# A change to a kernel

A Trainium2 kernel in raw Bass. Each change is traced through the code before it is run; then its result is given, and at the end why.

## The inputs

From the reference program:

~~~python
D_MODEL = 1024
BATCH = 1
SEQ = 256
DEPTH = 2
N_HEADS = 16
HEAD_DIM = D_MODEL // N_HEADS
Q_BLOCK = 128
POOL_WINDOWS = (2, 4, 8, 16)
N_POOL_GROUPS = len(POOL_WINDOWS)
POOL_CH = D_MODEL // N_POOL_GROUPS
N_EXPERTS = 32
N_EXPERT_GROUPS = 4
EXPERTS_PER_GROUP = N_EXPERTS // N_EXPERT_GROUPS
TOPK_GROUPS = 1
TOP_K = 2
D_FF_EXPERT = D_MODEL // 2
EXPERT_BLOCK = 256
N_MIXERS = 2
N_ATTN = (DEPTH + 1) // 2
N_POOL = DEPTH // 2
RMS_EPS = 1e-6
N_EVEN = (DEPTH + 1) // 2
N_ODD = DEPTH // 2
M_WIDTH = D_MODEL // 2
M_HEADS = 4
M_HEAD_DIM = M_WIDTH // M_HEADS
M_CONV = 4
QKV_BLOCK = 4
M_CHUNK = 64
S_WIDTH = D_MODEL // 2
S_GROUP = 16
S_GROUPS = S_WIDTH // S_GROUP
S_STATE = 64
DT_MIN = 1e-3
DT_MAX = 1e-1
IN_EVEN = 2 * M_WIDTH + S_WIDTH
MIX_EVEN = M_WIDTH + S_WIDTH
H_EXPAND = 128
H_HEADS = D_MODEL // H_EXPAND
H_WIDTH = H_HEADS * H_EXPAND
H_CHUNK = 64
IN_ODD = 4 * H_WIDTH
D_FF = -(-8 * D_MODEL // (3 * 256)) * 256
EPS = 1e-6
_drawn_inputs = setup_inputs
def setup_inputs(seed=0):
    out = dict(first_inputs(seed))
    for name, value in second_inputs(seed + 1).items():
        if name != "x":
            out[name + "_2"] = value
    return out
def setup_inputs(seed=0):
    import zlib
    import numpy as np
    out = dict(_drawn_inputs(seed))
    spreads = {}
    factors = {'ab_conv_b_2': 4.808,
     'ab_a_re_2': 200.0,
     'ab_b_glu_2': 27.221,
     'c_lb_raw_2': 7.749,
     'ab_a_im_2': 31.6,
     'ab_log_dt_2': 34.472,
     'ab_b_re_2': 43.696,
     'ab_b_im_2': 43.944,
     'ab_c_re_2': 43.12,
     'ab_c_im_2': 44.504}
    for name, (base, spread) in spreads.items():
        noise = np.random.default_rng([zlib.crc32(name.encode()), seed]).standard_normal(out[name].shape)
        drawn = base * np.exp(spread * noise) if base else spread * noise
        out[name] = __import__('jax').numpy.asarray(drawn.astype(out[name].dtype))
    for name, factor in factors.items():
        out[name] = (out[name] * factor).astype(out[name].dtype)
    return out
~~~

## The kernel

This version passes the check below. Parts that the changes do not touch are left out, as marked.

~~~python
from contextlib import ExitStack
import numpy as np
import concourse.bass as bass
from concourse import mybir
ALU = mybir.AluOpType
ACT = mybir.ActivationFunctionType
F32 = mybir.dt.float32
I32 = mybir.dt.int32
U32 = mybir.dt.uint32
AX = mybir.AxisListType
P = 128
D = 1024
S = 256
TT = S // P
KD = D // P
N_HEADS, HEAD_DIM = 16, 64
WINDOWS = (2, 4, 8, 16)
N_EXPERTS, N_GROUPS, D_FF = 32, 4, 512
GROUP = N_EXPERTS // N_GROUPS
SLOTS = 32
QUAD = P // SLOTS
FIRST_QUADS = N_EXPERTS // QUAD
# ... lines 23 to 26 left out
BLOCKS = QUADS + 1
# ... lines 28 to 33 left out
EPS = 1e-6
# ... lines 35 to 37 left out
BAND = P + max(WINDOWS)
# ... lines 39 to 46 left out
def shape_constants():
    p = np.arange(P)[:, None]
    c = np.arange(P)[None, :]
    parts = {
# ... lines 51 to 54 left out
        "before": (p < c),
        "mask_ts": np.where(c > p, NEG, 0.0),
# ... lines 57 to 62 stand in the diff
        "bits_chunk": ((p // H_CHUNK == c // H_CHUNK) & (p <= c)),
    }
    at, where = 0, {}
# ... lines 66 to 68 left out
    return np.concatenate([np.asarray(a, np.float32) for a in parts.values()], 1), where
CONSTANTS, CONSTANT_AT = shape_constants()
# ... lines 71 to 75 left out
class Chain:
    def __init__(self, eng, sem):
        self.eng, self.sem, self.n = eng, sem, 0
# ... lines 79 to 83 left out
class WeightRing:
    def __init__(self, buffer, landed, used):
        self.buffer, self.landed, self.used = buffer, landed, used
        self.units = []
        self.landed_at = []
        self.slots = []
        self.free_at = []
        self.newest = [-1] * RING
        self.total = [0] * RING
        self.next = 0
    def add(self, key, source, k, n, loads=1, slot=None):
# ... lines 95 to 104 left out
    def take(self, pe, key):
        n = self.next
        self.next += 1
        want, _, k, m = self.units[n]
        assert want == key, (want, key)
        pe.wait_ge(self.landed[self.slots[n]], self.landed_at[n])
        return self.view(n, k, m)
def columns(w, c0, n):
    return w[:, c0:c0 + n].rearrange("(k p) n -> p k n", p=P)
def build_program(nc, A, out):
    with ExitStack() as ctx:
        def sb(name, shape, dt=F32):
            return ctx.enter_context(nc.sbuf_tensor(name, shape, dt))
        def sem(name):
            return ctx.enter_context(nc.semaphore(name))
# ... lines 120 to 122 left out
        xn = sb("xn", [P, TT, D])
        hT = sb("hT", [P, KD, S])
        arena = sb("arena", [P, 17 * 1024])
        cols = sb("cols", [P, 3 * P])
        mod = sb("mod", [P, 2, 6, KD])
        gain = sb("gain", [P, 2, 2, KD])
        gates = sb("gates", [P, 2, D])
        small = sb("small", [P, 64])
        ps = ctx.enter_context(nc.psum_tensor("ps", [P, 8, 512], F32))
        def const(name, rows=P):
            at, n = CONSTANT_AT[name]
            return consts[0:rows, at:at + n]
        ident, ones = const("ident"), const("ones")
        col_at, n = {}, 0
        for name, rows in VECTORS:
# ... lines 138 to 145 left out
        def col(name, i, n=1):
            return cols[:, col_at[name] + i:col_at[name] + i + n]
        LOW, TABLES = 7040, 15232
        def carve(start=0, limit=TABLES):
            at = [start]
            def take(*shape, dt=F32):
                n = int(np.prod(shape))
                v = arena[:, at[0]:at[0] + n]
                at[0] += n
                assert at[0] <= limit, at
                if dt is not F32:
                    v = v.bitcast(dt)
                names = "abcd"[:len(shape)]
                return v.rearrange(f"p ({' '.join(names)}) -> p {' '.join(names)}",
                                   **dict(zip(names, shape))) if len(shape) > 1 else v
            return take
        weights_landed = [sem(f"weights_landed{i}") for i in range(RING)]
        weights_used = sem("weights_used")
        stage_done = sem("stage_done")
        dve_step, pool_step = sem("dve_step"), sem("pool_step")
        ring = WeightRing(ring_buffer, weights_landed, weights_used)
        chain = {}
        uses = {"norm": 0, "turned norm": 0, "normed residual": 0}
        programs = {"pe": [], "act": [], "dve": [], "pool": []}
        stream = []
        def stage(pe=None, act=None, dve=None, pool=None):
            for name, f in (("pe", pe), ("act", act), ("dve", dve), ("pool", pool)):
                programs[name].append(f)
# ... lines 174 to 180 left out
        def release(pe):
            pe.drain().then_inc(weights_used, 1)
        def stream_units(first, last):
            def f(sp):
                for n in range(first, last):
                    _, source, k, m = ring.units[n]
# ... lines 187 to 193 left out
        take = carve()
        vector_rows = take(3, P)
        def load_vectors(eng, names):
            for name, rows in names:
                a = A[name]
                flat = a.rearrange(" ".join("abcd"[:len(a.shape)]) + " -> (" + " ".join("abcd"[:len(a.shape)]) + ")")
                at = col_at[name]
# ... lines 201 to 229 left out
        take = carve(TABLES, 17 * 1024)
# ... lines 231 to 233 left out
        take = carve(LOW, TABLES)
        cosT, sinT = take(S_PAIRS, S), take(S_PAIRS, S)
        take = carve(LOW)
        pool_row, pool_w, pool_gain = take(D), take(KD, 256), take(D)
        take = carve(14720)
        router, router_bias = take(KD, N_EXPERTS), take(N_EXPERTS)
# ... lines 240 to 382 left out
        c_spread, mod_summed, mod_rows_copied, mod_turned, mod_ready, gates_ready = (
            sem(f"cond_{n}") for n in ("c_spread", "mod_summed", "mod_rows_copied", "mod_turned", "mod_ready", "gates_ready"))
        WIDE = P // 4
        take = carve()
# ... lines 387 to 408 left out
        def condition_turn(pe, count, n0, n1):
            pe.wait_ge(mod_rows_copied, count)
            for j in range(4):
                ins = pe.matmul(ps[:, COND, 12 * j:12 * j + n1 - n0], mod_rows[:, j * P:(j + 1) * P],
                                const("chunk_rows")[:, n0:n1], start=True, stop=True)
            if n1 == 12:
                for j in range(4):
                    ins = pe.matmul(ps[:, COND, 64 + 4 * j:64 + 4 * (j + 1)], mod_rows.rearrange("q (p k) -> q k p", k=4)[:, j, :],
                                    const("chunk_rows")[:, 6:10], start=True, stop=True)
            ins.then_inc(mod_turned, 1)
        def condition_rows(dve, count):
            dve.wait_ge(mod_summed, count)
            dve.tensor_copy(mod_rows, ps[:, COND, :]).then_inc(mod_rows_copied, 1)
        def condition_finish(dve, count, layer, n0, n1):
            v = chain["dve"]
            def by_row(a):
                return a.rearrange("p (n j) -> p n j", j=4)
            flat = mod[:, layer].rearrange("p i k -> p (i k)")
            dve.wait_ge(mod_turned, count)
            v(dve.tensor_tensor(by_row(flat)[:, n0:n1, :],
                                ps[:, COND, 0:48].rearrange("p (j n) -> p n j", j=4)[:, 0:n1 - n0, :],
                                by_row(col("ada_b", 48 * layer, 48))[:, n0:n1, :], ALU.add))
            if n1 == 12:
                v(dve.tensor_tensor(by_row(flat[:, 24:40]), ps[:, COND, 64:80].rearrange("p (j n) -> p n j", j=4),
                                    by_row(ada_b_by4[:, layer, :]), ALU.add))
            if n0 == 0:
                ins = dve.scalar_tensor_tensor(out=gain[:, layer, 0, :], in0=mod[:, layer, 1, :], scalar=1.0,
                                               in1=col("norm_mix_g", 8 * layer, 8), op0=ALU.add, op1=ALU.mult)
            if n1 == 12:
                ins = dve.scalar_tensor_tensor(out=gain[:, layer, 1, :], in0=mod[:, layer, 4, :], scalar=1.0,
                                               in1=ffn_g_by4[:, layer, :], op0=ALU.add, op1=ALU.mult)
            ins.then_inc(mod_ready, 1)
            dve.wait_ge(mod_ready, count)
        def gate_row(pe, layer, g, bank):
            for k in range(KD):
                ins = pe.matmul(ps[:, bank + k // 4, (k % 4) * P:(k % 4 + 1) * P],
                                mod[:, layer, 3 * g + 2, k:k + 1].to_broadcast([P, P]), ident,
                                start=True, stop=True)
# ... lines 447 to 515 stand in the diff
            stream.append(stream_units(n0, len(ring.units)))
            def pe_(pe):
# ... lines 518 to 537 stand in the diff
        def attention():
# ... lines 539 to 666 left out
            def scores(pe, i):
# ... lines 668 to 671 left out
                for j in range(2):
                    rows = slice(64 * j, 64 * j + 64)
# ... lines 674 to 680 left out
            def weigh(pe, i):
# ... lines 682 to 689 left out
                ins.then_inc(turned, 1)
# ... lines 691 to 702 left out
            out_ready = sem("attn_out_ready")
            x_at = new_x()
            out_scratch = qkT[:, 0:8, :].rearrange("p n s -> p (n s)").rearrange("p (t d) -> p t d", t=TT)
            def heads_pe(pe):
                for i in range(N + 3):
# ... lines 708 to 714 left out
                        condition(pe, 1, i // 4, i % 4, i == 0, i == 11)
# ... lines 716 to 731 stand in the diff
                    keys = (qt + 1) * P
                    act.wait_ge(biased, i + 1)
                    if i >= 2:
                        act.wait_ge(turned, i - 1)
# ... lines 736 to 742 stand in the diff
                        qt, pair = divmod(i, 8)
# ... lines 744 to 751 left out
                    if 1 <= i <= N:
# ... lines 753 to 759 left out
                        ins.then_inc(normed, 1)
                    if 2 <= i < N + 2:
                        m = i - 2
                        n = 2 * (m // 8 + 1) * P
                        dve.wait_ge(turned, m + 1)
# ... lines 765 to 767 left out
                    if 3 <= i:
                        m = i - 3
                        qt, pair = divmod(m, 8)
                        dve.wait_ge(mixed, m + 1)
# ... lines 772 to 788 stand in the diff
        quad_w = const("bands")[:, 768:816].rearrange("p (n c e) -> p n c e", n=3, c=4)
        w_if = const("bands")[:, 816:912].rearrange("p (k n) -> p k n", k=12)
# ... lines 791 to 794 left out
        more_landed = [sem(f"more_landed{i}") for i in range(RING)]
# ... lines 796 to 806 stand in the diff
            top_in_group = take(TT, N_GROUPS, 8)
# ... lines 808 to 827 left out
            pick, pick_w, part, part2 = take(TT, P), take(TT, P), take(TT, P), take(TT, P)
            pick_wT = take(TT, P)
            xgT = take(KD, P)
            silu_g, prod = take(512), take(512)
            prodT = take(4, P)
            y = take(D)
# ... lines 834 to 839 stand in the diff
            pick_wT_b = spare[:, 512:768].rearrange("p (t c) -> p t c", t=TT)
            ended = y[:, 0:MORE * N_EXPERTS].rearrange("p (m e) -> p m e", m=MORE)
# ... lines 842 to 871 stand in the diff
                pe.wait_ge(member_ready, r0)
                pe.matmul(ps[:, 1, 0:32], const("before"), member[:, 0, :], start=True, stop=True)
# ... lines 874 to 876 left out
                pe.matmul(ps[:, 1, 64:96], ones, member[:, 1, :], start=False, stop=True).then_inc(ranked, 1)
            def route_dve(dve):
                v = chain["dve"]
# ... lines 880 to 885 stand in the diff
                v(dve.tensor_tensor(sel, scores, router_bias.unsqueeze(1).to_broadcast([P, TT, N_EXPERTS]), ALU.add))
# ... lines 887 to 922 left out
            count = ps[:, 1, 64:96]
# ... lines 924 to 1056 left out
            BXA, BXB, BG, BU = 4, 5, 6, 7
# ... lines 1058 to 1081 left out
            def quads_pe(pe):
# ... lines 1083 to 1115 left out
                def down(i, phase, tokens, banks, freed=weights_used, one=None):
                    halves = [w.rearrange("p (k n) -> p k n", k=2) for h in range(2) for w in unit(i, 8 + 2 * phase + h, freed or one or weights_used)]
                    for half, bank in enumerate(banks):
                        for k in range(2):
                            for j in range(QUAD):
# ... lines 1121 to 1126 left out
                                if freed is not None and half == k == 1 and (j == 1 or j == 3 and phase == 0):
                                    ins.then_inc(freed, 1)
# ... lines 1129 to 1134 stand in the diff
                            ins = pe.matmul(ps[:, 2 * half + t, :], weights[:, t, :], values[:, half * 512:(half + 1) * 512],
                                            start=opens, stop=False, skip_group_check=True)
# ... lines 1137 to 1139 left out
                def quad(i, b, opens=False, overflow=False):
                    freed = more_used if overflow else weights_used
                    pe.wait_ge(weighted, j0 + b + 1)
                    pe.wait_ge(xa_taken, j0 + b + 1)
                    turn_weights(BXA)
                    pe.wait_ge(xb_taken, j0 + b + 1)
                    pe.wait_ge(y_taken, 2 * b + (2 * j0 + 2))
                    up(i, 0, 0, xgT, BG, g_ready, freed)
# ... lines 1148 to 1153 stand in the diff
                    pe.wait_ge(prod_done, i0 + b + 1)
                    turn_prod(BG, prod)
# ... lines 1156 to 1159 left out
                def wide_quad(i, b):
                    pe.wait_ge(weighted, j0 + b + 1)
                    pe.wait_ge(xa_taken, j0 + b + 1)
                    turn_weights(BXA)
                    pe.wait_ge(xb_taken, j0 + b + 1)
                    pe.wait_ge(y_taken, 2 * b + (2 * j0 + 2))
                    up(i, 0, 0, xgT, BG, g_ready, None)
                    pe.wait_ge(w_copied, i0 + b + 1)
                    pe.wait_ge(picked, j0 + b + 2)
                    gather(pe)
                    pe.wait_ge(weighted, j0 + b + 2)
                    turn_weights(BU)
                    up(i, 0, 1, xgT, BG, g_ready, None)
                    pe.wait_ge(xa_taken, j0 + b + 2)
                    up(i, 0, 0, xgT_b, BXA, g_ready)
                    pe.wait_ge(xb_taken, j0 + b + 2)
# ... lines 1176 to 1205 left out
            def quads_act(act):
                act.wait_ge(gathered, 2 * j0 + 2)
# ... lines 1208 to 1210 left out
                def take_half(b, to):
                    act.wait_ge(gathered, 2 * b + (2 * j0 + 2))
                    for k in range(4, 8):
                        ins = taken_x(act, to, k, True)
                    ins.then_inc(xb_taken, 1)
                def silu(b, to, bank):
                    act.wait_ge(g_ready, i0 + b + 1)
                    act.activation(to, ps[:, bank, :], ACT.Silu).then_inc(silu_done, 1)
                def quad(i, b, overflow=False):
                    silu(b, silu_g, BG)
                    take_half(b + 1, xgT)
                def wide_quad(b):
                    take_half(b + 1, xgT_b)
# ... lines 1224 to 1230 stand in the diff
                shape = [P, TT, P]
                slot = const("iota").unsqueeze(1).to_broadcast(shape)
                step0 = (4 + 5 * BLOCKS) * layer
                def step(ins, count):
                    ins.then_inc(quad_step, 1)
                    dve.wait_ge(quad_step, step0 + count)
                def build(count, between=None):
                    for n, a in enumerate((part, part2)):
                        step(dve.tensor_tensor(a, slot, dest[:, :, n:n + 1].to_broadcast(shape), ALU.is_equal), count + n + 1)
                    dve.tensor_tensor(pick, part, part2, ALU.add).then_inc(picked, 1)
# ... lines 1241 to 1244 left out
                    dve.tensor_tensor(pick_w, part, part2, ALU.add).then_inc(weighted, 1)
                build(0, gate_dve)
                dve.wait_ge(gathered, 2 * j0 + 1)
# ... lines 1248 to 1253 left out
                def copy_weights(b, to, bank):
                    dve.wait_ge(w_turned, i0 + b + 1)
                    dve.tensor_copy(to, ps[:, bank, 0:2 * P].rearrange("p (t c) -> p t c", t=TT)).then_inc(w_copied, 1)
                def next_pick(b):
                    count = 4 + 5 * b
                    step(dve.tensor_scalar(dest, dest, float(-P), None, ALU.add), count + 1)
                    dve.wait_ge(gathered, 2 * b + (2 * j0 + 2))
# ... lines 1261 to 1267 left out
                def copy_prod(b, to, bank):
                    dve.wait_ge(p_turned, i0 + b + 1)
                    dve.tensor_copy(to, ps[:, bank, :].rearrange("p (f c) -> p f c", f=4)).then_inc(p_copied, 1)
                def take_half(b, to):
                    dve.wait_ge(gathered, 2 * b + (2 * j0 + 1))
# ... lines 1273 to 1291 stand in the diff
                    next_pick(b)
                    take_half(b + 1, xgT_b)
# ... lines 1294 to 1297 left out
                    copy_prod(b, prodT, BG)
                    copy_prod(b + 1, prodT_b, BXA)
# ... lines 1300 to 1329 stand in the diff
                    pool.dma_start(gates[:, 0, :], A["norm_final_g"].partition_broadcast(P)).then_inc(final_gain_loaded, 16)
                    for n, name in enumerate(("ab_wq_2", "ab_wk_2", "ab_wv_2")):
# ... lines 1332 to 1337 left out
        def pool_weights(pool):
# ... lines 1339 to 1344 left out
            row = pool_row.rearrange("p (g e) -> p g e", g=4)
# ... lines 1346 to 1348 left out
        def add_from_psum(dve):
            for t in range(TT):
                for half in range(2):
                    cols_ = slice(512 * half, 512 * half + 512)
# ... lines 1353 to 1366 stand in the diff
                    first, later = const("bands")[:, at:at + BAND], const("bands")[:, at + BAND:at + BAND + P]
# ... lines 1368 to 1373 left out
                for t in range(TT):
                    for g in range(4):
                        pe.wait_ge(*((pooled_act, 2 * (g // 2) + 2) if g % 2 else (pooled_dve, 2 * (g // 2) + 2)))
                        for k in range(2):
                            ins = pe.matmul(ps[:, 2 * (g // 2) + t, (g % 2) * 256:(g % 2 + 1) * 256],
                                            hT[:, 2 * g + k, t * P:(t + 1) * P], pool_w[:, 2 * g + k, :],
# ... lines 1380 to 1393 stand in the diff
                    dve.tensor_scalar(o, i, c, None, ALU.mult).then_inc(pooled_dve, 1)
                for t in range(TT):
                    dve.wait_ge(pool_y, t + 1)
                    for half in range(2):
# ... lines 1398 to 1428 stand in the diff
            ssq, ms, rt, rstd = small[:, 52:56], small[:, 56:58], small[:, 58:60], small[:, 60:62]
            u = TT * n
            if scale_cols is not None:
                turns = uses["turned norm"]
# ... lines 1433 to 1435 left out
            def at(t):
                return 2 * u + each * t + 1
            def turned_to(k, t):
                o = (k % 2) * S + t * P
                return hT[:, k, t * P:(t + 1) * P], ps[:, 4 + k // 2, o:o + P]
            def act_tile(act, t):
                act.wait_ge(ready, base + 2 * t + 2)
                for half in range(2):
                    ins = act.activation(xn[:, t, halves[half]], ps[:, 2 * half + t, :], ACT.Square,
                                         accum_out=ssq[:, 2 * half + t:2 * half + t + 1])
                ins.then_inc(summed, 1)
                act.wait_ge(meaned, at(t))
                act.activation(rt[:, t:t + 1], ms[:, t:t + 1], ACT.Sqrt).then_inc(rooted, 1)
                if scale_cols is None:
                    return
                act.wait_ge(x_ready, x_at + t)
                act.activation(xn[:, t, :], x[:, t, :], ACT.Square, accum_out=ssq[:, t:t + 1]).then_inc(summed, 1)
                act.wait_ge(meaned, at(t) + 1)
                act.activation(rt[:, t:t + 1], ms[:, t:t + 1], ACT.Sqrt).then_inc(rooted, 1)
                for k in (2, 3, 6, 7):
                    act.wait_ge(turned, 2 * (u + t) + k // 4 + 1)
# ... lines 1457 to 1498 left out
            def dve_(dve):
                for t in range(TT):
                    dve_tile(dve, t)
# ... lines 1502 to 1504 left out
            def pe_(pe):
                units = [ring.take(pe, (tag, c)) for c in range(2)]
                for t in range(TT):
                    for c, w in enumerate(units):
                        for k in range(KD):
                            ins = pe.matmul(ps[:, 2 * c + t, :], fT[:, k, t * P:(t + 1) * P], w[:, k, :],
                                            start=(k == 0), stop=(k == KD - 1))
                        ins.then_inc(block_ready, 1)
                        if t == TT - 1:
                            release(pe)
                for t in range(TT):
                    pe_tile(pe, t)
# ... lines 1517 to 1519 left out
        def feed_forward(layer, scale_cols):
            w1, w3, w2 = A["ffn_w1_2"][layer], A["ffn_w3_2"][layer], A["ffn_w2_2"][layer]
            FT = F_FF // P
# ... lines 1523 to 1582 left out
            def dve_(dve):
                for f in range(FT):
                    dve.wait_ge(silu_done, f0 + f + 1)
                    dve.tensor_tensor(aT[:, f, :], silu[:, f % 2, :], ps[:, f % 8, S:2 * S], ALU.mult).then_inc(act_ready, 1)
                dve_after(dve)
# ... lines 1588 to 1837 left out
                def take_y(c):
                    dve.wait_ge(y_ready, c + 1)
                    dve.scalar_tensor_tensor(out=yT[:, c, :], in0=usT[:, c, :], scalar=col("ab_d_2", c),
                                             in1=ps[:, Y, 0:S], op0=ALU.mult, op1=ALU.add).then_inc(y_taken, 1)
# ... lines 1842 to 2313 left out
~~~

## The check

Each version is built for the chip and then run in the instruction-level simulator with its race detector on. The run must end, and the outputs must be finite and agree with the reference within bounds. A version can fail by a data race, a semaphore race, a deadlock, NaN or inf, wrong values, a read of memory that it has not written, or a refusal by the build. The simulator fills memory that was never written with NaN and refuses most reads of bytes that still belong to an earlier tile.

## Change 1, to the kernel above

~~~diff
--- before.py
+++ after.py
@@ -57,6 +57,7 @@
         "mask_st": np.where(p > c, NEG, 0.0),
         "iota": np.broadcast_to(c, (P, P)),
         "bands": pooling_bands(),
+        "fold": (np.arange(32)[None, :] == p % 32),
         "quads": (np.repeat(np.arange(32), 4)[None, :] == p // 4),
         "half": (np.arange(2)[None, :] == p // 64),
         "odd16": (np.arange(2)[None, :] == (p // 16) % 2),
@@ -447,69 +448,77 @@
             ins.then_inc(gates_ready, 1)
         def take_gate_row(act, count, row, bank):
             act.wait_ge(gates_ready, count)
-            act.copy(row.rearrange("p (b n) -> p b n", b=2), ps[:, bank:bank + 2, :])
+            act.copy(row.rearrange("p (b n) -> p b n", b=2), ps[:, bank:bank + 2, :]).then_inc(gates_taken, 1)
         s5_copied = sem("s5_copied")
         s5_loads, s5_act, s5_args, s5_first, s5_pe_turn, s5_columns, s5_second, s5_pe_wide, s5_matrices = s5_parameters()
         norm_signals = [sem(f"norm_{n}") for n in ("summed", "meaned", "rooted", "scaled", "turned")]
-        x_ready, h_act, h_dve = sem("x_ready"), sem("h_act"), sem("h_dve")
+        x_ready, h_act, h_dve, h_first = sem("x_ready"), sem("h_act"), sem("h_dve"), sem("h_first")
         uses["x"] = 0
         def new_x():
             uses["x"] += TT
             return uses["x"] - TT + 1
-        def norm_steps(scale_cols, shift_cols=None, turn=True, by4=False, x_at=None):
-            summed, meaned, rooted, scaled, turned = norm_signals
-            u, turns = uses["norm"], uses["turned norm"]
-            uses["norm"] += 1
-            uses["turned norm"] += turn
-            ssq, ms, rt, rstd = small[:, 0:2], small[:, 2:4], small[:, 4:6], small[:, 6:8]
-            def act_sums(act):
-                for t in range(TT):
-                    if x_at is not None:
-                        act.wait_ge(x_ready, x_at + t)
-                    act.activation(xn[:, t, :], x[:, t, :], ACT.Square, accum_out=ssq[:, t:t + 1]).then_inc(summed, 1)
-                act.wait_ge(meaned, u + 1)
-                act.activation(rt, ms, ACT.Sqrt).then_inc(rooted, 1)
-            def act_out(act):
-                for k in (2, 3, 6, 7):
-                    act.wait_ge(turned, 4 * turns + k // 2 + 1)
-                    o, i = hT[:, k, :], ps[:, k // 2, (k % 2) * S:(k % 2 + 1) * S]
-                    act.activation(o, i, ACT.Identity, scale=scale_cols[:, k:k + 1],
-                                   bias=shift_cols[:, k:k + 1] if shift_cols is not None else 0.0).then_inc(h_act, 1)
-            def dve_scale(dve):
-                v = chain["dve"]
-                dve.wait_ge(summed, TT * (u + 1))
-                dve.tensor_scalar(ms, ssq, 1.0 / D, EPS, ALU.mult, ALU.add).then_inc(meaned, 1)
-                dve.wait_ge(rooted, u + 1)
-                v(dve.reciprocal(rstd, rt))
-                for t in range(TT):
-                    o, i = xn[:, t, :], x[:, t, :]
-                    if by4:
-                        o = o.rearrange("q (h k p) -> q h p k", h=2, k=4)
-                        i = i.rearrange("q (h p k) -> q h p k", h=2, k=4)
-                    dve.tensor_scalar(o, i, rstd[:, t:t + 1], None, ALU.mult).then_inc(scaled, 1)
-            def dve_out(dve):
-                for k in (0, 1, 4, 5):
-                    dve.wait_ge(turned, 4 * turns + k // 2 + 1)
-                    o, i = hT[:, k, :], ps[:, k // 2, (k % 2) * S:(k % 2 + 1) * S]
-                    if shift_cols is not None:
-                        ins = dve.tensor_scalar(o, i, scale_cols[:, k:k + 1], shift_cols[:, k:k + 1], ALU.mult, ALU.add)
+        class norm_steps:
+            def __init__(self, scale_cols=None, shift_cols=None, turn=True, by4=False, x_at=None, bank=4):
+                self.scale_cols, self.shift_cols, self.by4, self.x_at, self.bank = scale_cols, shift_cols, by4, x_at, bank
+                self.u, self.turns = TT * uses["norm"], 4 * uses["turned norm"]
+                uses["norm"] += 1
+                uses["turned norm"] += turn
+            def column(self, n, t):
+                return small[:, TT * n + t:TT * n + t + 1]
+            BY_ACT, BY_DVE = (2, 3, 6, 7), (0, 1, 4, 5)
+            def turned_to(self, k, t):
+                on_dve = k in self.BY_DVE
+                at = (self.BY_DVE if on_dve else self.BY_ACT).index(k) * P
+                return hT[:, k, t * P:(t + 1) * P], ps[:, self.bank + 2 * t + on_dve, at:at + P]
+            def act_square(self, act, t):
+                if self.x_at is not None:
+                    act.wait_ge(x_ready, self.x_at + t)
+                act.activation(xn[:, t, :], x[:, t, :], ACT.Square, accum_out=self.column(0, t)).then_inc(norm_signals[0], 1)
+            def act_root(self, act, t):
+                act.wait_ge(norm_signals[1], self.u + t + 1)
+                act.activation(self.column(2, t), self.column(1, t), ACT.Sqrt).then_inc(norm_signals[2], 1)
+            def act_out(self, act, t):
+                act.wait_ge(norm_signals[4], self.turns + 2 * t + 1)
+                for k in self.BY_ACT:
+                    o, i = self.turned_to(k, t)
+                    act.activation(o, i, ACT.Identity, scale=self.scale_cols[:, k:k + 1],
+                                   bias=self.shift_cols[:, k:k + 1] if self.shift_cols is not None else 0.0)\
+                        .then_inc(h_act if t else h_first, 1)
+            def dve_root(self, dve, t):
+                dve.wait_ge(norm_signals[0], self.u + t + 1)
+                dve.tensor_scalar(self.column(1, t), self.column(0, t), 1.0 / D, EPS, ALU.mult, ALU.add).then_inc(norm_signals[1], 1)
+                dve.wait_ge(norm_signals[2], self.u + t + 1)
+                chain["dve"](dve.reciprocal(self.column(3, t), self.column(2, t)))
+            def dve_scale(self, dve, t):
+                self.dve_root(dve, t)
+                o, i = xn[:, t, :], x[:, t, :]
+                if self.by4:
+                    o = o.rearrange("q (h k p) -> q h p k", h=2, k=4)
+                    i = i.rearrange("q (h p k) -> q h p k", h=2, k=4)
+                dve.tensor_scalar(o, i, self.column(3, t), None, ALU.mult).then_inc(norm_signals[3], 1)
+            def dve_out(self, dve, t):
+                dve.wait_ge(norm_signals[4], self.turns + 2 * t + 2)
+                for k in self.BY_DVE:
+                    o, i = self.turned_to(k, t)
+                    c = self.scale_cols[:, k:k + 1]
+                    if self.shift_cols is not None:
+                        ins = dve.tensor_scalar(o, i, c, self.shift_cols[:, k:k + 1], ALU.mult, ALU.add)
                     else:
-                        ins = dve.tensor_scalar(o, i, scale_cols[:, k:k + 1], None, ALU.mult)
-                    ins.then_inc(h_dve, 1)
-            def pe_turn(pe):
-                pe.wait_ge(scaled, TT * (u + 1))
-                for k in range(KD):
-                    for t in range(TT):
-                        ins = pe.transpose(ps[:, k // 2, (k % 2) * S + t * P:(k % 2) * S + (t + 1) * P],
-                                           xn[:, t, k * P:(k + 1) * P], ident)
-                    if k % 2:
-                        ins.then_inc(turned, 1)
-            return act_sums, act_out, dve_scale, dve_out, pe_turn
+                        ins = dve.tensor_scalar(o, i, c, None, ALU.mult)
+                    ins.then_inc(h_dve if t else h_first, 1)
+            def pe_turn(self, pe, t):
+                pe.wait_ge(norm_signals[3], self.u + t + 1)
+                for part in (self.BY_ACT, self.BY_DVE):
+                    for k in part:
+                        ins = pe.transpose(self.turned_to(k, t)[1], xn[:, t, k * P:(k + 1) * P], ident)
+                    ins.then_inc(norm_signals[4], 1)
+        def root_ready(act):
+            act.activation(small[:, 63:64], ones[:, 0:1], ACT.Sqrt)
         def wait_h(eng, turns):
             eng.wait_ge(h_act, 4 * turns)
             eng.wait_ge(h_dve, 4 * turns)
         def first_norm():
-            act_sums, act_out, dve_scale, dve_out, pe_turn = norm_steps(gain[:, 0, 0, :], mod[:, 0, 0, :])
+            norm = norm_steps(gain[:, 0, 0, :], mod[:, 0, 0, :], bank=0)
             n0 = len(ring.units)
             for pair in range(4):
                 add_condition(0, 0, pair)
@@ -518,20 +527,27 @@
                 pe.wait_ge(c_spread, 1)
                 for pair in range(4):
                     if pair == 3:
-                        pe_turn(pe)
+                        for t in range(TT):
+                            norm.pe_turn(pe, t)
                     condition(pe, 0, 0, pair, pair == 0, pair == 3)
                 condition_summed(pe)
                 condition_turn(pe, 1, 0, 4)
             def act_(act):
-                act_sums(act)
+                for t in range(TT):
+                    norm.act_square(act, t)
+                for t in range(TT):
+                    norm.act_root(act, t)
                 act.wait_ge(mod_ready, 1)
-                act_out(act)
+                for t in range(TT):
+                    norm.act_out(act, t)
             def dve_(dve):
                 spread(dve)
-                dve_scale(dve)
+                for t in range(TT):
+                    norm.dve_scale(dve, t)
                 condition_rows(dve, 1)
                 condition_finish(dve, 1, 0, 0, 4)
-                dve_out(dve)
+                for t in range(TT):
+                    norm.dve_out(dve, t)
             stage(pe_, act_, dve_)
         head_norm_signals = [sem("heads_meaned"), sem("heads_rooted")]
         log_sigmoid_signals = [sem("log_sigmoid_exp"), sem("log_sigmoid_ln")]
@@ -716,16 +732,17 @@
                     if i == 12:
                         condition_summed(pe)
                 pe.wait_ge(stored, N)
-                for c in range(2):
-                    w = ring.take(pe, ("attn_out", c))
-                    for t in range(TT):
+                units = [ring.take(pe, ("attn_out", c)) for c in range(2)]
+                for t in range(TT):
+                    for c, w in enumerate(units):
                         for k in range(KD):
                             ins = pe.matmul(ps[:, 2 * c + t, :], oT[:, k, t * P:(t + 1) * P], w[:, k, :],
                                             start=(k == 0), stop=(k == KD - 1))
                         ins.then_inc(out_ready, 1)
-                    release(pe)
-                    if c == 0:
-                        condition_turn(pe, 3, 0, 12)
+                        if t == c == 0:
+                            condition_turn(pe, 3, 0, 12)
+                        if t == TT - 1:
+                            release(pe)
             def heads_act(act):
                 for i in range(N):
                     qt, pair = divmod(i, 8)
@@ -736,7 +753,7 @@
                     for j in range(2):
                         act.activation(probs[:, i % 2, j, 0:keys], ps[:, 2 * (i % 2) + j, 0:keys], ACT.Exp,
                                        scale=0.125, bias=nb[:, i, j:j + 1], accum_out=rs[:, i, j:j + 1]).then_inc(exped, 1)
-            def heads_dve(dve):
+            def heads_dve(dve, after):
                 v = chain["dve"]
                 for i in range(N + 3):
                     if i < N:
@@ -772,17 +789,18 @@
                         dve.tensor_copy(oT[:, pair, qt * P:(qt + 1) * P], ps[:, 6, 0:P]).then_inc(stored, 1)
                     if i == 12:
                         condition_rows(dve, 3)
-                for c in range(2):
-                    if c == 1:
-                        condition_finish(dve, 3, 1, 0, 12)
-                    for t in range(TT):
+                for t in range(TT):
+                    for c in range(2):
                         half = slice(512 * c, 512 * c + 512)
-                        dve.wait_ge(out_ready, 2 * c + t + 1)
+                        dve.wait_ge(out_ready, 2 * t + c + 1)
                         v(dve.tensor_tensor(out_scratch[:, t, half], ps[:, 2 * c + t, :], gates[:, 0, half], ALU.mult))
                         ins = dve.tensor_tensor(x[:, t, half], x[:, t, half], out_scratch[:, t, half], ALU.add)
-                        if c == 1:
-                            ins.then_inc(x_ready, 1)
+                        if t == c == 0:
+                            condition_finish(dve, 3, 1, 0, 12)
+                    ins.then_inc(x_ready, 1)
+                    after(dve, t)
             return heads_pe, heads_act, heads_dve, s5_second, x_at
+        gates_taken, parts_taken = sem("gates_taken"), sem("route_parts_taken")
         route_signals = [sem("route_" + n) for n in (
             "logits_ready", "scores_ready", "member_ready", "ranked", "table_ready")]
         ab_loads = sem("ab_loads")
@@ -796,11 +814,10 @@
         more_used = sem("more_used")
         def experts(layer, lead):
             lead_pe, lead_act, lead_dve, lead_pool, x_at = lead
-            act_sums, act_out, dve_scale, dve_out, pe_turn = norm_steps(
-                gain[:, layer, 1, :], mod[:, layer, 3, :], by4=True, x_at=x_at)
+            norm = norm_steps(gain[:, layer, 1, :], mod[:, layer, 3, :], by4=True, x_at=x_at)
             turns = uses["turned norm"]
             G, H = gain[:, layer, 1, :], mod[:, layer, 3, :]
-            rows = ((2, 0, 1, gates[:, 1, :], 4), (3, 1, 0, pool_row, 6)) if layer == 0 else ((4, 1, 1, gates[:, 1, :], 4),)
+            rows = ((2, 0, 1, gates[:, 1, :]), (3, 1, 0, pool_row)) if layer == 0 else ((4, 1, 1, gates[:, 1, :]),)
             take = carve(0, LOW)
             scores = take(TT, N_EXPERTS)
             sel = take(TT, N_EXPERTS)
@@ -834,6 +851,7 @@
             take = carve(11136) if layer == 0 else None
             xgT_b = gates[:, 0, :].rearrange("p (k c) -> p k c", k=KD)
             y_b, silu_b = gates[:, 0, :], y[:, 0:512]
+            by_part = y[:, 0:S]
             spare = take(768) if layer == 0 else const("bands")[:, 0:768]
             prod_b = y[:, 512:1024]
             prodT_b = spare[:, 0:512].rearrange("p (f c) -> p f c", f=4)
@@ -842,30 +860,39 @@
             placed = y.rearrange("p (m e) -> p m e", m=N_EXPERTS)
             logits_ready, scores_ready, member_ready, ranked, table_ready = route_signals
             r0 = layer + 1
-            def norm_pe(pe):
-                if layer == 0:
-                    pe.wait_ge(mod_ready, 3)
-                for _, of, g, _, bank in rows:
-                    gate_row(pe, of, g, bank)
-                pe_turn(pe)
-            def norm_act(act):
-                act_sums(act)
-                for count, _, _, row, bank in rows:
-                    take_gate_row(act, count, row, bank)
-                act_out(act)
+            def norm_dve(dve, t):
+                if t:
+                    norm.dve_out(dve, 0)
+                norm.dve_scale(dve, t)
+                if t:
+                    norm.dve_out(dve, 1)
+            def gate_rows_pe(pe):
+                for count, of, g, _ in rows:
+                    if count == 3:
+                        pe.wait_ge(mod_ready, 3)
+                    pe.wait_ge(gates_taken, count - 1)
+                    gate_row(pe, of, g, 2)
+            def gate_rows_act(act):
+                for count, _, _, row in rows:
+                    take_gate_row(act, count, row, 2)
             def route_act(act):
-                act.wait_ge(logits_ready, r0)
-                act.activation(scores, ps[:, 0, 0:TT * N_EXPERTS].rearrange("p (t e) -> p t e", t=TT), ACT.Sigmoid)\
+                act.wait_ge(logits_ready, 2 * layer + 2)
+                act.activation(scores, ps[:, 1, 0:TT * N_EXPERTS].rearrange("p (t e) -> p t e", t=TT), ACT.Sigmoid)\
                     .then_inc(scores_ready, 1)
                 if layer == 0:
                     s5_matrices(act)
             def route_pe(pe):
                 pe.wait_ge(router_loaded, 32)
                 wait_h(pe, turns)
-                for t in range(TT):
-                    for k in range(KD):
-                        ins = pe.matmul(ps[:, 0, t * 32:(t + 1) * 32], hT[:, k, t * P:(t + 1) * P], router[:, k, :],
-                                        start=(k == 0), stop=(k == KD - 1))
+                for r in range(2):
+                    for g in range(4):
+                        ins = pe.matmul(ps[32 * g:32 * g + 32, 0, 0:S], router[:, 4 * r + g, :], hT[:, 4 * r + g, :],
+                                        start=(r == 0), stop=(r == 1))
+                ins.then_inc(logits_ready, 1)
+                pe.wait_ge(parts_taken, layer + 1)
+                for t in range(TT):
+                    ins = pe.matmul(ps[:, 1, t * 32:(t + 1) * 32], by_part[:, t * P:(t + 1) * P], const("fold"),
+                                    start=True, stop=True)
                 ins.then_inc(logits_ready, 1)
                 if layer == 0:
                     s5_pe_wide(pe)
@@ -880,6 +907,8 @@
                 iota_e = const("iota")[:, 0:N_EXPERTS]
                 def by_group(a):
                     return a.rearrange("p t (g e) -> p t g e", g=N_GROUPS)
+                dve.wait_ge(logits_ready, 2 * layer + 1)
+                dve.tensor_copy(by_part, ps[:, 0, 0:S]).then_inc(parts_taken, 1)
                 v(dve.memset(group_score, NEG))
                 dve.wait_ge(router_loaded, 32)
                 dve.wait_ge(scores_ready, r0)
@@ -1129,6 +1158,8 @@
                         if phase:
                             ins.then_inc(y_ready, 1)
                 def combine(b, weights, values, opens=False, freed=weights_used):
+                    if opens:
+                        pe.wait_ge(gates_taken, rows[-1][0])
                     for half in range(2):
                         pe.wait_ge(y_taken, 2 * b + (2 * j0 + 3 + half))
                         for t in range(TT):
@@ -1148,6 +1179,8 @@
                     up(i, 0, 1, xgT, BG, g_ready, freed)
                     up(i, 4, 0, xgT, BU, u_ready, freed, one=freed)
                     up(i, 4, 1, xgT, BU, u_ready, freed)
+                    if opens:
+                        gate_rows_pe(pe)
                     pe.wait_ge(w_copied, i0 + b + 1)
                     pe.wait_ge(picked, j0 + b + 2)
                     gather(pe, freed)
@@ -1224,7 +1257,9 @@
                     silu(b, silu_g, BG)
                     silu(b + 1, silu_b, BXA)
                     take_half(b + 2, xgT)
-                quad(0, 0)
+                silu(0, silu_g, BG)
+                gate_rows_act(act)
+                take_half(1, xgT)
                 wide_quad(WIDE_QUAD)
                 each_quad(act, quad, ((silu_done, 1), (xb_taken, 1)))
             def quads_dve(dve):
@@ -1273,19 +1308,21 @@
                     for k in range(4):
                         ins = taken_x(dve, to, k, False)
                     ins.then_inc(xa_taken, 1)
-                def take_y(b, to, banks):
+                def take_y(b, to, banks, first_y=False):
+                    if first_y:
+                        dve.wait_ge(gates_taken, rows[0][0])
                     dve.wait_ge(y_ready, 2 * b + (2 * i0 + 1))
                     dve.tensor_tensor(to[:, 0:512], ps[:, banks[0], :], gates[:, 1, 0:512], ALU.mult).then_inc(y_taken, 1)
                     dve.wait_ge(y_ready, 2 * b + (2 * i0 + 2))
                     dve.tensor_tensor(to[:, 512:1024], ps[:, banks[1], :], gates[:, 1, 512:1024], ALU.mult).then_inc(y_taken, 1)
-                def quad(i, b, overflow=False):
+                def quad(i, b, overflow=False, first=False):
                     dve.wait_ge(combined, j0 + b + 1)
                     copy_weights(b, pick_wT, BXA)
                     next_pick(b)
                     multiply(b, silu_g, BU)
                     take_half(b + 1, xgT)
                     copy_prod(b, prodT, BG)
-                    take_y(b, y, (BU, BG))
+                    take_y(b, y, (BU, BG), first)
                 def wide_quad(b):
                     dve.wait_ge(combined, j0 + b + 1)
                     copy_weights(b, pick_wT, BXA)
@@ -1300,30 +1337,34 @@
                     take_y(b, y, (BU, BG))
                     take_y(b + 1, y_b, (BXB, BXA))
                     take_half(b + 2, xgT)
-                quad(0, 0)
+                quad(0, 0, first=True)
                 wide_quad(WIDE_QUAD)
                 each_quad(dve, quad, ((w_copied, 1), (prod_done, 1), (xa_taken, 1), (p_copied, 1), (y_taken, 2), (picked, 1), (weighted, 1)),
                           steps=5)
             def all_pe(pe):
                 lead_pe(pe)
-                norm_pe(pe)
+                for t in range(TT):
+                    norm.pe_turn(pe, t)
                 route_pe(pe)
                 quads_pe(pe)
             def all_act(act):
                 lead_act(act)
-                norm_act(act)
+                for t in range(TT):
+                    norm.act_square(act, t)
+                    norm.act_root(act, t)
+                for t in range(TT):
+                    norm.act_out(act, t)
                 route_act(act)
                 quads_act(act)
+                root_ready(act)
             def all_dve(dve):
-                lead_dve(dve)
-                dve_scale(dve)
-                dve_out(dve)
+                lead_dve(dve, norm_dve)
                 route_dve(dve)
                 quads_dve(dve)
             def all_pool(pool):
                 if lead_pool is not None:
                     lead_pool(pool)
-                pool.wait_ge(picked, j0 + 1)
+                pool.wait_ge(gates_taken, rows[-1][0])
                 (s5_tables if layer else pool_weights)(pool)
                 if layer:
                     pool.wait_ge(combined, j0 + 1 + WIDE_QUAD + 2)
@@ -1353,14 +1394,13 @@
                     ins = dve.tensor_tensor(x[:, t, cols_], x[:, t, cols_], ps[:, 2 * half + t, :], ALU.add)
                 ins.then_inc(x_ready, 1)
         def pooling():
-            act_sums, _, dve_scale, _, _ = norm_steps(None, turn=False, x_at=new_x())
-            u = uses["norm"]
+            norm = norm_steps(turn=False, x_at=new_x())
             scale_cols = gain[:, 1, 0, :]
             x_at = new_x()
             def channel(k):
                 return hT[:, k, :], ps[:, 4 + k // 2, (k % 2) * S:(k % 2 + 1) * S], scale_cols[:, k:k + 1]
             def pe_(pe):
-                pe.wait_ge(norm_signals[3], TT * u)
+                pe.wait_ge(norm_signals[3], norm.u + TT)
                 for k in range(KD):
                     o = ps[:, 4 + k // 2, (k % 2) * S:(k % 2 + 1) * S]
                     at = (k // 2) * (BAND + P)
@@ -1380,14 +1420,18 @@
                                             start=(k == 0), stop=(k == 1))
                     ins.then_inc(pool_y, 1)
             def act_(act):
-                act_sums(act)
+                for t in range(TT):
+                    norm.act_square(act, t)
+                for t in range(TT):
+                    norm.act_root(act, t)
                 for k in (2, 3, 6, 7):
                     act.wait_ge(banded, k // 2 + 1)
                     o, i, c = channel(k)
                     act.activation(o, i, ACT.Identity, scale=c).then_inc(pooled_act, 1)
-            def dve_(dve):
+            def dve_(dve, after):
                 add_from_psum(dve)
-                dve_scale(dve)
+                for t in range(TT):
+                    norm.dve_scale(dve, t)
                 for k in (0, 1, 4, 5):
                     dve.wait_ge(banded, k // 2 + 1)
                     o, i, c = channel(k)
@@ -1398,31 +1442,42 @@
                         cols_ = slice(512 * half, 512 * half + 512)
                         ins = dve.tensor_tensor(x[:, t, cols_], x[:, t, cols_], ps[:, 2 * half + t, :], ALU.add)
                     ins.then_inc(x_ready, 1)
+                    after(dve, t)
             return pe_, act_, dve_, None, x_at
         def final_norm():
-            act_sums, _, dve_scale, _, _ = norm_steps(None, turn=False, x_at=new_x())
-            u = uses["norm"]
-            act_sums2, act_out2, dve_scale2, dve_out2, pe_turn2 = norm_steps(col("norm_g_2", 0, 8), x_at=new_x())
+            last = norm_steps(turn=False, x_at=new_x())
+            norm = norm_steps(col("norm_g_2", 0, 8), x_at=new_x())
+            def pe_(pe):
+                for t in range(TT):
+                    norm.pe_turn(pe, t)
             def act_(act):
-                act_sums(act)
-                act_sums2(act)
-                act_out2(act)
+                for t in range(TT):
+                    last.act_square(act, t)
+                for t in range(TT):
+                    last.act_root(act, t)
+                for t in range(TT):
+                    norm.act_square(act, t)
+                    norm.act_root(act, t)
+                for t in range(TT):
+                    norm.act_out(act, t)
             def dve_(dve):
                 add_from_psum(dve)
-                dve_scale(dve)
                 dve.wait_ge(final_gain_loaded, 16)
                 for t in range(TT):
-                    dve.wait_ge(norm_signals[3], TT * (u - 1) + t + 1)
-                    dve.tensor_tensor(x[:, t, :], xn[:, t, :], gates[:, 0, :], ALU.mult).then_inc(x_ready, 1)
-                dve_scale2(dve)
-                dve_out2(dve)
-            stage(pe_turn2, act_, dve_)
+                    last.dve_root(dve, t)
+                    dve.scalar_tensor_tensor(out=x[:, t, :], in0=x[:, t, :], scalar=last.column(3, t), in1=gates[:, 0, :],
+                                             op0=ALU.mult, op1=ALU.mult).then_inc(x_ready, 1)
+                norm.dve_scale(dve, 0)
+                norm.dve_scale(dve, 1)
+                for t in range(TT):
+                    norm.dve_out(dve, t)
+            stage(pe_, act_, dve_)
         residual_signals = [sem(f"residual_{n}") for n in (
-            "gain_loaded", "summed", "meaned", "rooted", "scaled", "turned", "h_first")]
+            "gain_loaded", "summed", "meaned", "rooted", "scaled", "turned")]
         def load_gain(act, n, gain_row):
             act.dma_start(gates[:, (n + 1) % 2, :], gain_row.partition_broadcast(P)).then_inc(residual_signals[0], 16)
         def residual_norm(ready, n, scale_cols):
-            gain_loaded, summed, meaned, rooted, scaled, turned, h_first = residual_signals
+            gain_loaded, summed, meaned, rooted, scaled, turned = residual_signals
             x_at = new_x()
             row_gain = gates[:, (n + 1) % 2, :]
             base = 4 * n
~~~

### Trace

1. Hunks in order.
 - Constants: `fold` [128,32] is added.
 - `take_gate_row` increments `gates_taken`. `norm_steps` becomes a class with per-t steps, split banks `bank+2t+on_dve`, and a shared `h_first`. `root_ready` writes `small[:,63:64]`.
 - `first_norm` calls the steps with bank=0.
 - Attention output: PE loops t then c, releases at t==1, and `condition_turn` moves to t==c==0. DVE loops t then c and calls `after(dve, t)`.
 - New semaphores `gates_taken` and `parts_taken`.
 - `experts`: gate rows move into the opening quad on banks 2 and 3. Router logits go through bank 0 column tiles, `by_part`, then bank 1.
 - `combine`, `quad`, `take_y` and `all_pool` get `gates_taken` waits.
 - `pooling` and `final_norm` are rewritten per t. `residual_signals` loses `h_first`.

2. `fold` costs 128 bytes per partition; `const` finds regions by name, so later offsets shift together. The size line of `consts` is left out. Is the table right? Column e is 1 where p % 32 == e, which matches rows 32g+e.

3. Norm counts. `u = TT*index`. Summed, meaned, rooted and scaled each get one increment per t, and the waits are u+t+1. `turned` gets two per t, so 4 per norm, and `self.turns = 4*uses` matches. ACT waits turns+1 and turns+3; DVE waits turns+2 and turns+4. PE fills the ACT bank first, then the DVE bank, and MATMULs complete in program order, as the Trainium skill's TensorE page states. For bank=4, t=0: ACT reads bank 4, DVE bank 5; t=1: 6 and 7. While PE writes bank 5, ACT reads only bank 4, so no bank is shared.

4. `wait_h` asks for 4*turns on `h_act` and `h_dve`. Only t=1 increments those, 4 each per norm, so the totals are the old ones. The t=0 writes carry `h_first` and precede t=1 on the same engine; ScalarE and VectorE queues are strict FIFO per the skill. Does anything wait on `h_first`? No printed line does. Inside `residual_norm` the name now resolves to the outer semaphore, which by then holds 8 per earlier turned norm. A wait in lines 1457 to 1498 with an old count would be met early, but those lines are left out, so this stays a residual risk.

5. `first_norm`: ACT issues squares 0 and 1, then roots 0 and 1. DVE `dve_scale(0)` waits summed 1, gives meaned 1, waits rooted 1; ACT reaches root 0 after both squares. No cycle. Outputs wait on `mod_ready` on ACT and follow `condition_finish` on DVE.

6. Attention output. PE increments `out_ready` in order (t,c) = 00, 01, 10, 11, giving 1 to 4; DVE waits 2t+c+1, which agrees. Two ring units are held at once; `project_out` already takes two together. `condition_turn(pe, 3, ...)` waits `mod_rows_copied`, issued by DVE at i==12, earlier. DVE `condition_finish` waits `mod_turned` 3, which PE issues without needing DVE after group 0. `ins.then_inc(x_ready, 1)` uses the c=1 add; `condition_finish` has its own local `ins`.

7. Does `after` deadlock? DVE for t=0: `dve_scale(0)` needs ACT square 0 (`x_ready` x_at) and root 0, which ACT issues before square 1. For t=1: `dve_out(0)` waits PE `pe_turn(0)`, which follows t=1's matmuls; those wait for nothing from DVE at that point. Then `dve_scale(1)`, with ACT square 1 released by the second `x_ready`. It advances. PE transposes for t=1 hit banks 6 and 7 only after scaled u+2, later on DVE than `condition_finish`, so a COND bank there is already read. In pooling, PE enters `pe_turn(0)` after both `pool_y` groups; DVE reads banks 0 to 3 meanwhile, PE writes 4 and 5.

8. Were ACT's waits lost? Formerly ACT took gate rows before `act_out`, which ordered it after `mod`. Now `act_square` waits `x_ready`, raised by DVE, the engine that writes `mod` and `gain` through `condition_finish` and waits `mod_ready` there. For layer 0, parameters of count 2 are needed; that call is left out, but on DVE the same tile's `dve_out` uses them too.

9. Router. Output `ps[32*g:32*g+32, 0, 0:S]`: start partitions 0, 32, 64, 96, 256 columns of one bank. Groups are open together in bank 0, one per quadrant; the skill says `first_mm` clears bank × written quadrants, so r=0 starts leave other quadrants alone. Row 32g+e holds k=g plus k=4+g. The second matmul contracts 128 rows of `by_part` with `fold`, summing g, giving [tokens, 32]. Values equal the old sum up to rounding.

10. `logits_ready` reaches 2*layer+1, then +2; DVE waits the first, ACT the second. `parts_taken` is layer+1. `by_part` is `y[:,0:256]`; `placed` aliases it, but DVE waits `scores_ready` after ACT after PE's fold read, before those writes. Bank 1 is reused by rank matmuls after `member_ready`, which follows the sigmoid through `scores_ready`. `s5_pe_wide` runs right after the logits; whether it writes bank 1 while ACT reads is in left-out lines.

11. Gate rows. Layer 0: PE waits `gates_taken` 1 and writes banks 2, 3; ACT, after `silu(0)`, waits `gates_ready` 2, copies, gives 2. PE waits 2, writes again; ACT gives 3. Layer 1 waits 3, gives 4. ACT's `silu(0)` needs `g_ready`, issued before `gate_rows_pe`. PE's next waits need DVE, which copies weights without needing gates. `combine` with `opens` waits 3 or 4 before opening banks 0 to 3; `take_y` first waits 2 or 4 before reading `gates[:,1]`. Both loops close. Count 1 comes from an attention call to `take_gate_row` that is not printed; `gates_ready` count 2 presupposes it.

12. `all_pool` now waits `gates_taken` instead of `picked`. `gate_rows_pe` comes after PE's `weighted` j0+1 wait, so `router` and `router_bias` are finished before `s5_tables` overwrites the area. In layer 0, `pool_row` is written by the count 3 copy before `pool_weights` reads it.

13. `final_norm`: `scalar_tensor_tensor` takes x, a [P,1] column and `gates[:,0,:]`, all in SBUF from partition 0. ACT reads x in `last.act_square` before summed, which DVE awaits before overwriting. `norm.act_square` waits the new `x_ready`. Column reuse: column 2 is rewritten by ACT only after `x_ready`, behind the reciprocal; column 1 by DVE after rooted. `root_ready` touches column 63; printed uses end at 61.

14. The riskiest new access is the gate rows sharing banks 2 and 3 with the combine accumulators, closed by `pe.wait_ge(gates_taken, rows[-1][0])`. What remains is unseen: `h_first` in `residual_norm`, and the banks of `s5_pe_wide`. No printed line fails, so the forecast is a pass.

Verdict before the run: it passes the check (chance of passing: 72 in 100).

### Result

The version deadlocked.

~~~text
DeadlockException: Deadlock detected!
simulate(): machine quiescent with 53 timeline(s) still parked — deadlock:
  core 0 I-1402: parked on SemWait { wait: SyncWait { sync_type: semaphore, id: 106, ant_name: Some("weights_used"), wait_mode: sem_ge_imm, wait_value: Some(226), wait_reg: None }, receive_overhead_ns: 0 }
  core 0 I-4448: parked on SemWait { wait: SyncWait { sync_type: semaphore, id: 134, ant_name: Some("norm_scaled"), wait_mode: sem_ge_imm, wait_value: Some(11), wait_reg: None }, receive_overhead_ns: 29 }
~~~

## Trying a fix

The second parked wait asks `norm_scaled` for 11. Six `norm_steps` objects are made in order: first, experts 0, pooling, experts 1, then `last` and `norm` in `final_norm`. The last has `u = 10`, so its `pe_turn(pe, 0)` waits for 11. Only `dve_scale` raises `norm_signals[3]`. The change calls `last.dve_root` and a fused `scalar_tensor_tensor` that raises only `x_ready`, so the four earlier norms give 8 and `norm` ends at 10. The 226 belongs to `weights_used`; likely it is the weight stream waiting for releases behind the stopped turn. A repair must count scaled norms apart from all norms, since `last` still raises summed, meaned and rooted. A separate count keeps the fused operation. The printed wait in `pooling` takes the same count.

~~~diff
--- before.py
+++ after.py
@@ -455,4 +455,5 @@
         x_ready, h_act, h_dve, h_first = sem("x_ready"), sem("h_act"), sem("h_dve"), sem("h_first")
         uses["x"] = 0
+        uses["scaled norm"] = 0
         def new_x():
             uses["x"] += TT
@@ -462,4 +463,6 @@
                 self.scale_cols, self.shift_cols, self.by4, self.x_at, self.bank = scale_cols, shift_cols, by4, x_at, bank
                 self.u, self.turns = TT * uses["norm"], 4 * uses["turned norm"]
+                self.scales = TT * uses["scaled norm"]
+                uses["scaled norm"] += 1
                 uses["norm"] += 1
                 uses["turned norm"] += turn
@@ -508,5 +511,5 @@
                     ins.then_inc(h_dve if t else h_first, 1)
             def pe_turn(self, pe, t):
-                pe.wait_ge(norm_signals[3], self.u + t + 1)
+                pe.wait_ge(norm_signals[3], self.scales + t + 1)
                 for part in (self.BY_ACT, self.BY_DVE):
                     for k in part:
@@ -1401,5 +1404,5 @@
                 return hT[:, k, :], ps[:, 4 + k // 2, (k % 2) * S:(k % 2 + 1) * S], scale_cols[:, k:k + 1]
             def pe_(pe):
-                pe.wait_ge(norm_signals[3], norm.u + TT)
+                pe.wait_ge(norm_signals[3], norm.scales + TT)
                 for k in range(KD):
                     o = ps[:, 4 + k // 2, (k % 2) * S:(k % 2 + 1) * S]
@@ -1447,4 +1450,5 @@
         def final_norm():
             last = norm_steps(turn=False, x_at=new_x())
+            uses["scaled norm"] -= 1
             norm = norm_steps(col("norm_g_2", 0, 8), x_at=new_x())
             def pe_(pe):
~~~

The final turns now wait for 9 and 10, which the two `norm.dve_scale` calls supply. Earlier norms keep their counts, pooling still waits for 6, and the summed, meaned and rooted counts stay on `u`. The new counter adds no wait. What remains is a fault hidden behind the stop: `h_first` is now shared with `residual_norm`, where unprinted lines might wait on an old count, and the later stages have not yet been reached. Chance of passing: 82 in 100.

The patched version passed the check.

The run confirms that the count of `norm_scaled` was the fault; it does not test the `pooling` edit alone, where the count stays 6, and the patched version was not run on a chip. The patch cures the fault and gives up no overlap. "A repair must count scaled norms apart" is too strong: two increments of `norm_signals[3]` for `last` would also fill the count. The words on the weight stream were a guess at left-out lines.

## Why change 1 failed

The rule, from the code and message, is that a semaphore threshold must not exceed the increments issued. Before the change the first of the two final norms called `dve_scale(dve)` as well, so each object that advanced the offset also raised the signal.

A chip would hang too: the Trainium skill's page on debugging hangs names unsatisfiable semaphore waits as a cause. Not run there.

The trace in hindsight. Step 3 went wrong: "Summed, meaned, rooted and scaled each get one increment per t, and the waits are u+t+1." It was assumed that every object calls all the methods of the class. Step 13 visited `final_norm` and checked operands and column reuse, but never counted `norm_signals[3]` there.

The printed code would have shown it: of the class's DVE methods, the new lines call only `last.dve_root` for the first of the two final norms. That method touches signals 0, 1 and 2, and the fused operation after it raises only `x_ready`.

Step 14 is therefore false in "No printed line fails". The gate rows it ranked riskiest are untouched by the repair, and the patched version passes with them. The `h_first` doubt of step 4 also stands unchanged there, so it was no fault for this check.

To carry over. When a change fuses or drops a step that increments a shared semaphore, count that semaphore's increments for every object that advances the offset, and compare the total with each later threshold, separately for each signal.
